# A change to a kernel

A Trainium2 kernel in raw Bass. Each change is traced through the code before it is run; then its result is given, and at the end why.

## The inputs

From the reference program:

~~~python
D_MODEL = 1024
BATCH = 1
SEQ = 256
DEPTH = 1
MIX_WIDTH = D_MODEL
POOL_WIDTH = MIX_WIDTH // 2
POOL_WINDOWS = (2, 4, 8, 16)
N_POOL_GROUPS = len(POOL_WINDOWS)
POOL_GROUP_DIM = POOL_WIDTH // N_POOL_GROUPS
ATTN_WIDTH = MIX_WIDTH - POOL_WIDTH
HEAD_DIM = 64
N_ATTN_HEADS = ATTN_WIDTH // HEAD_DIM
DILATED_BRANCHES = ((128, 1), (512, 4), (2048, 16))
ATTN_BLOCK = 128
IN_WIDTH = POOL_WIDTH + 3 * ATTN_WIDTH
N_REL_BUCKETS = 32
REL_MAX_EXACT = N_REL_BUCKETS // 2
REL_MAX_DISTANCE = 2048
N_EXPERTS = 32
TOP_K = 4
D_EXPERT = D_MODEL
SWIGLU_LIMIT = 7.0
SWIGLU_ALPHA = 1.702
MOE_BLOCK = 128
PLE_DIM = 256
NORM_EPS = 1e-6
NEG_INF = -1e30
DEPTH_2 = 2
N_A_LAYERS = DEPTH_2 // 2
N_B_LAYERS = DEPTH_2 - N_A_LAYERS
LRU_WIDTH = D_MODEL
LRU_HEADS = 8
LRU_BLOCK = LRU_WIDTH // LRU_HEADS
CONV_WIDTH = 4
LRU_C = 8.0
ATTN_HEADS = 16
ATTN_HEAD_DIM = 64
ATTN_WIDTH_2 = ATTN_HEADS * ATTN_HEAD_DIM
Q_BLOCK = 128
PEER_HEADS = 8
PEER_NKEYS = 128
PEER_TOPK = 16
PEER_QDIM = 256
def setup_inputs(seed=0):
    out = dict(first_inputs(seed))
    for name, value in second_inputs(seed + 1).items():
        if name != "x":
            out[name + "_2"] = value
    return out
def setup_inputs(seed=0):
    import zlib
    import numpy as np
    out = dict(_drawn_inputs(seed))
    spreads = {}
    factors = {'b_gate_up': 8.0,
     'b_down': 8.0,
     'g_ple': 6.614,
     'norm_mix_2': 5.139,
     'a_b_r_2': 8.0,
     'a_b_i_2': 8.0,
     'kv_norm_2': 14.609,
     'norm_ffn_2': 35.966,
     'norm_ple_2': 64.0,
     'final_norm_2': 8.045}
    for name, (base, spread) in spreads.items():
        noise = np.random.default_rng([zlib.crc32(name.encode()), seed]).standard_normal(out[name].shape)
        drawn = base * np.exp(spread * noise) if base else spread * noise
        out[name] = __import__('jax').numpy.asarray(drawn.astype(out[name].dtype))
    for name, factor in factors.items():
        out[name] = (out[name] * factor).astype(out[name].dtype)
    return out
~~~

## The kernel

This version passes the check below. Parts that the changes do not touch are left out, as marked.

~~~python
from contextlib import ExitStack
import numpy as np
import concourse.bass as bass
import concourse.mybir as mybir
F32 = mybir.dt.float32
F32R = mybir.dt.float32r
BF16 = mybir.dt.bfloat16
I32 = mybir.dt.int32
U32 = mybir.dt.uint32
ACT = mybir.ActivationFunctionType
ALU = mybir.AluOpType
AX_X = mybir.AxisListType.X
P = 128
T = 256
D = 1024
DT = D // P
# ... lines 17 to 27 left out
EXPERTS, TOP_K = 32, 4
# ... lines 29 to 39 left out
PH, PTOP, PKEYS = 8, 16, 128
# ... lines 41 to 43 left out
PICKS = UNITS * PTOP
SHARE = 2
SHARES = PTOP // SHARE
PHASES = 2 * TT
PHASE = PH * PTOP
# ... lines 49 to 78 left out
EARLY, RESIDENT = 16, 11
AHEAD = (EARLY, RESIDENT)
SCRATCH = 4096
C_IDENT, C_ONES, C_TRIU, C_NTRI, C_NONES, C_IOTA = (P * k for k in range(6))
# ... lines 83 to 94 left out
def constants():
    k, m = np.arange(P)[:, None], np.arange(P)[None, :]
    base = np.concatenate([
        k == m, np.ones((P, P)), k < m, -1.0 * (k > m), -np.ones((P, P)), np.broadcast_to(m, (P, P)),
        np.broadcast_to(np.concatenate([1.0 / np.minimum(np.arange(PAD) + 1, w) for w in POOL_WINDOWS]), (P, 4 * PAD)),
# ... lines 100 to 104 left out
    return base, np.ascontiguousarray(np.broadcast_to(mask, (P, SPAN))), hot
def plan():
    first, n = {}, 0
    for name, chunks in (
        ("w_in", 16), ("w_pool", 1), ("w_out", 8), ("ple0", 8),
# ... lines 110 to 118 left out
def ring_plan(first):
    begin, end = first["proj_0"], first["late"] + DT - 2
    slot = [n % RING if n < begin else (n - begin) % CHAIN_RING for n in range(end)]
    count = [slot[:n + 1].count(slot[n]) for n in range(end)]
    freed_by = [max((m + 1 for m in range(n) if slot[m] == slot[n]), default=0) for n in range(end)]
# ... lines 124 to 142 left out
class Tally:
    def __init__(self, eng, sem):
        self.eng, self.sem, self.n, self.turns = eng, sem, 0, 0
    def mark(self, ins):
        ins.then_inc(self.sem, 1)
        self.n += 1
        return self.n
    def wait(self, n=None):
        self.eng.wait_ge(self.sem, self.turns + (self.n if n is None else n))
    def link(self, ins):
        self.mark(ins)
        self.wait()
# ... lines 155 to 159 left out
def program(nc, io, out):
    first = plan()
    slot, slot_loads, freed_by = ring_plan(first)
    with ExitStack() as ctx:
# ... lines 164 to 167 left out
        big = sb("big", [P, BIG])
# ... lines 169 to 177 left out
        small = sb("small", [P, 4064])
# ... lines 179 to 184 left out
        nones, iota = con[:, C_NONES:C_NONES + P], con[:, C_IOTA:C_IOTA + P]
# ... lines 186 to 197 left out
        x_ready, h_ready = sem("x_ready"), sem("h_ready")
        sq_ready, ss_done, rms_ready = sem("sq_ready"), sem("ss_done"), sem("rms_ready")
        eps_ready, p_loaded = sem("eps_ready"), sem("p_loaded")
        dve_step, act_step = sem("dve_step"), sem("act_step")
        names = (
# ... lines 203 to 211 left out
            "z_done ln_ready spm_ready rc_done arg_ready w_exp a_ready o_done o_ready tile_done scored sq_tile ss_tile rt_tile gates_done sums_in sq_summed root_turned col_ready kept_used "
            "out_ready out_stored moe_step gu_used dn_used"
        ).split()
        S = {n: sem(n) for n in names}
# ... lines 216 to 218 left out
        kept_loaded = sem("kept_loaded")
# ... lines 220 to 236 left out
        probT = [hT[:, (2 + k) * SPAN:(3 + k) * SPAN] for k in range(2)]
        r_max, r_idx = small[:, 0:16], small[:, 16:32]
        r_idxf, r_nmax = small[:, 32:40], small[:, 40:42]
        r_root, r_col = small[:, 42:44], small[:, 46:48]
        r_four, r_left = small[:, 68:84], small[:, 84:148]
        r_exp, r_sum, r_rec, r_gate = small[:, 48:56], small[:, 56:58], small[:, 58:60], small[:, 60:68]
        r_bias, r_logit = small[:, 3008:3040], small[:, 160:224]
        r_hot = small[:, 256:512]
        r_mask, r_gmat = small[:, 512:576], small[:, 576:640]
        r_rank1 = small[:, 640:640 + TT * EXPERTS]
        r_cntf, r_cnt = small[0:1, 4062:4063], small[0:1, 4063:4064].bitcast(I32)
        r_gmatT = small[0:32, 1280:1280 + T]
        m_sel = small[:, 2560:2560 + TT * CAP]
        m_slots = small[:, 2048:2048 + BANK]
        m_gate = small[:, 1536:1536 + TT * P]
        m_gateT = small[:, 1792:1792 + T]
        MW = DT * CAP
        m_x = tail[:, 0:MW]
        m_h2 = tail[:, 512:512 + MW]
        m_gu = tail[:, 1024:2048]
        m_y = tail[:, 2048:2560]
        m_g, m_u, m_sig, m_h = (tail[:, 2560 + MW * k:2560 + MW * (k + 1)] for k in range(4))
        G_X, G_GU, G_Y, G_OUT = 0, 1, 3, 4
        lru = [big[:, 2 * W:3 * W], big[:, 3 * W:4 * W], mT, big[:, 0:W], big[:, W:2 * W], big[:, 3 * W:4 * W]]
        a_out = [big[:, 4 * ROW + c * D:4 * ROW + (c + 1) * D] for c in range(DT)]
        sp, edge = small[:, 0:96], small[:, 96:120]
        both_gains, sum_gains = small[:, 120:128], small[:, 128:136]
        corner, corner_part = small[:, 136:160], small[:, 160:184]
        sq_sums = small[:, 2048:2048 + T]
        w_ri = big[:, (ROWS - 1) * ROW:ROWS * ROW]
        CHAIN = 10 * ROW
        at = lambda a, n: big[:, CHAIN + a:CHAIN + a + n]
        xk, hd, hd2 = hT, xT[:, 0:D], xT[:, D:2 * D]
        k2, v2, q2 = at(0, 2 * D), at(2 * D, 2 * D), hd
        scr, gatebuf = at(4 * D, D), at(5 * D, D)
        a_buf, sp_buf, w_buf, spm_buf = at(6 * D, D), at(7 * D, D), hd2, small[:, 3520:3520 + 4 * P]
        pq2 = at(6 * D, 2 * D)
        early = [tile(spare, k, D) for k in range(3)] + [at(k * D, D) for k in (8, 9, 10, 11, -4, -3, -2, -1, 0, 1, 2, 3, 6)]
        late = [at(k * D, D) for k in range(4)]
# ... lines 276 to 282 stand in the diff
            return at[:, :, tt * P:(tt + 1) * P]
        def narrow(bank, c):
            return ps[:, bank + c // 4, (c % 4) * P:(c % 4 + 1) * P]
        keys0 = (scr, gatebuf)
        first_cols = (at(7 * D, D), small[:, 1024:2048])
        def asked(z, tt):
            return scr if z else (at(7 * D, D), mT[:, D:2 * D])[tt]
        def ask_bank(z, tt):
            return ((4, 4), (4, 0))[z][tt]
        def score_bank(z, tt):
            return ((0, 4), (4, 0))[z][tt]
        def of_tile(buf, b, tt):
# ... lines 295 to 302 stand in the diff
        cv = small[:, 1024:1024 + PICKS]
        rows_at = small[:, 1280:1280 + PICKS].bitcast(U32)
        dots, acts, coef = (small[:, 1536 + k * PICKS:1536 + (k + 1) * PICKS] for k in range(3))
        diag_at = small[:, 2304:2304 + DIAGS * SIDE]
        fold = small[:, 2816:2816 + SIDE]
        def rows(n):
            b = row_buffer(n)
            if b < ROWS:
                return big[:, b * ROW:(b + 1) * ROW]
            return ring[:, CHAIN_RING:RING, :].rearrange("p k d -> p (k d)")
        def diagonal(n):
            return diag_at[:, n % DIAGS * SIDE:(n % DIAGS + 1) * SIDE]
        def sides_of_rows():
            return slice(0, SIDE), slice(SIDE, P)
        def merged(f):
            return MERGED_BEFORE + f + 1
        def tok_bank(f):
            return (6, 0, 2, 0)[f]
        def out_bank(f):
            return (2, 4, 6, 4)[f]
        def last_bank(c):
            return (tok_bank(LAST), out_bank(LAST))[c // 4] + c % 4 // 2
        def pair_a(q):
            return (2, 0, 2, 2)[q]
        def pair_b(q):
            return (6, 4, 6, 6)[q]
        def update(q, i):
            return (0, 3, 6, 8)[q] + i
        def turn_no(q, i):
            return (0, 3, 6, 7)[q] + i
        def gains_before(q, i):
            return (0, 16, 32, 36)[q] + (0, 4, 12)[i]
        w_router = small[:, 3520:3520 + DT * EXPERTS]
        w_down_bias, w_first_proj = spare[0:EXPERTS, 2 * D:3 * D], [tail[:, 4608 + c * D:4608 + (c + 1) * D] for c in range(2)]
        def moe_slots(k, n, odd):
            if odd and k < RING_DEEP:
                return ring.rearrange("p k d -> p (k d)")[:, k * MOE_COLS:(k + n) * MOE_COLS]
            if odd and k < TWO_DEEP:
                return hs[:, (k - RING_DEEP) * MOE_COLS:(k - RING_DEEP + n) * MOE_COLS]
# ... lines 342 to 350 left out
        def _(sync):
# ... lines 352 to 361 left out
            def first_gate(cs):
                for c in cs:
                    load(first["ple0"] + c, io["w_ple_gate"][c * P:(c + 1) * P, :])
# ... lines 365 to 429 left out
            sync.dma_start(relb, io["rel_bias"]).then_inc(attn_loaded, 16)
            for n in range(3, DT):
                w_in(n)
            sync.dma_start(moe_bias, io["b_gate_up"]).then_inc(bias_loaded, 16)
            sync.dma_start(r_bias, io["b_router"].partition_broadcast(P)).then_inc(bias_loaded, 16)
            sync.dma_start(w_router, io["w_router"]).then_inc(bias_loaded, 16)
            for n in range(DT, 2 * DT):
                w_in(n)
            load(first["w_pool"], io["w_pool"], 4 * P)
            dense("w_out", io["w_out"])
            gate_up(0, False)
            down(0)
            sync.dma_start(w_down_bias, io["b_down"]).then_inc(p_loaded, 16)
            sync.dma_start(pT[:, :], io["p0"]).then_inc(p_loaded, 16)
            sync.wait_ge(S["biased"], HEADS1)
            sync.wait_ge(w_used, first["w_pool"] + 1)
            for c in range(2):
                sync.dma_start(w_first_proj[c], io["w_ple_proj"][c * P:(c + 1) * P, :]).then_inc(p_loaded, 16)
            expert_weights(0)
            sync.wait_ge(S["count_ready"], 1)
            count = sync.value_load(r_cnt, min_val=0, max_val=T)
            with ExitStack() as nest:
                for level in range(1, PASSES):
                    nest.enter_context(sync.If(count > CAP * level))
                    expert_weights(level)
            first_gate(range(DT))
            sync.wait_ge(x_ready, 8)
            for k, gate in enumerate(("w_r", "w_i")):
                sync.dma_start(w_ri[:, k * D:(k + 1) * D], io[gate]).then_inc(block_loaded, 16)
            def out_weights(part, cs):
                for c in cs:
                    sync.dma_start(a_out[c], io["a_w_out"][c * P:(c + 1) * P, :]).then_inc(a_out_loaded[part], 16)
            def keys_values(ks):
                for k in ks:
                    c, z = k % DT, k // DT
                    sync.dma_start(early[k], io["w_kv"][c * P:(c + 1) * P, z * SLOT:(z + 1) * SLOT]).then_inc(kept_loaded, 16)
            out_weights(0, range(0, 6))
            for k in range(2):
                sync.dma_start(first_cols[k], io["first_q"][k]).then_inc(first_loaded, 16)
            for z in range(2):
                sync.dma_start(keys0[z], io["sub_keys"][0][:, z * SLOT:(z + 1) * SLOT]).then_inc(block_loaded, 16)
            sync.wait_ge(S["ss_tile"], 1)
            keys_values(range(3, 7))
            dense("a_x", io["a_w_in"])
            keys_values((*range(0, 3), *range(7, EARLY)))
            for c in range(DT):
                load(first["a_y"] + c, io["a_w_in"][c * P:(c + 1) * P, SLOT:2 * SLOT])
            sync.wait_ge(S["gates_done"], 4)
            out_weights(1, range(6, DT))
            dense("wqa", io["peer_w_q"][0], 2)
            def ple_chain(q):
                if q == 0:
                    sync.wait_ge(S["tile_done"], 1)
                    sync.dma_start(pT[:, :], io["p2"][0]).then_inc(p_loaded, 16)
                for c in range(2):
                    load(first[f"proj_{q}"] + c, io["ple_w_proj"][0][c * P:(c + 1) * P, :])
                dense(f"ple_{q}", io["ple_w_gate"][0])
            w, keys = io["peer_w_q"][1], io["sub_keys"][1]
            for q in range(TT):
                ple_chain(q)
                for k in range(AHEAD[q], 2 * DT):
                    c, z = k % DT, k // DT
                    load(first[f"kv{q}"] + k - AHEAD[q],
                         io["w_kv"][c * P:(c + 1) * P, z * SLOT:(z + 1) * SLOT])
                dense(f"bq{q}", io["b_w_q"])
                dense(f"bo{q}", io["b_w_o"])
                for z in range(2):
                    for c in range(DT):
                        load(first[f"ask{z}_{q}"] + c, w[c * P:(c + 1) * P, z * SLOT:(z + 1) * SLOT])
                    load(first[f"keys{z}_{q}"], keys[:, z * SLOT:(z + 1) * SLOT])
            sync.wait_ge(w_used, first["proj_1"] + 2)
            sync.dma_start(pT[:, :], io["p2"][1]).then_inc(p_loaded, 16)
            sync.wait_ge(w_used, first["keys1_1"] + 1)
            for k in range(2 + DT):
                w = (io["ple_w_proj"] if k < 2 else io["ple_w_gate"])[1]
                c = k if k < 2 else k - 2
                if k < len(late):
                    sync.dma_start(late[k], w[c * P:(c + 1) * P, :]).then_inc(kept_loaded, 16)
                else:
                    load(first["late"] + k - len(late), w[c * P:(c + 1) * P, :])
            sync.dma_start(hd2, io["final_row"].partition_broadcast(P)).then_inc(bias_loaded, 16)
            for tt in range(TT):
                for z in range(2):
                    sync.wait_ge(S["out_ready"], 2 * tt + (2 if tt else z + 1))
                    sync.dma_start(out[tt * P:(tt + 1) * P, z * BANK:(z + 1) * BANK], scr[:, z * BANK:(z + 1) * BANK])\
                        .then_inc(S["out_stored"], 16)
            sync.wait_ge(S["out_stored"], 64)
        @block.tensor
        def _(pe):
# ... lines 519 to 525 left out
            def dense(n, src, bank, ready=None, at=0, between=None, cs=range(DT)):
                for c in cs:
                    if ready is not None:
                        pe.wait_ge(ready, at + c + 1)
# ... lines 530 to 534 left out
                    if between:
                        between(c)
            hsrc = lambda c: tile(hT, c)
# ... lines 538 to 544 left out
            dense(first["w_in"], hsrc, 0, S["u_ready"], 0, between=norms_and_bias)
            pe.wait_ge(S["row_ready"], 1)
            pe.wait_ge(rms_ready, 1)
            for c in range(DT):
                pe.wait_ge(h_ready, c + 1)
# ... lines 550 to 658 left out
            def expert_pass(level):
# ... lines 660 to 705 left out
                def mix(n):
                    pe.wait_ge(S["ytok_ready"], n + 1)
                    pe.wait_ge(S["gates_copied"], n + 1)
                    for c in range(DT // 2):
                        for side in range(2):
                            at = slice(side * CAP, (side + 1) * CAP)
                            last = pe.matmul(half(G_OUT, side * DT // 2 + c), m_y[at, c * P:(c + 1) * P], m_gateT[at, :],
                                             start=False, stop=True, skip_group_check=True)
                    last.then_inc(S["mixed"], 1)
# ... lines 715 to 722 left out
                def down(n, between=None):
# ... lines 724 to 726 left out
                    for k in range(DN_CHUNKS):
# ... lines 728 to 730 left out
                        if between and k == 1:
                            between()
# ... lines 733 to 739 left out
                def expert(e, turns=True, mixes=True, gathers=True, pair=None, odd=None):
# ... lines 741 to 747 left out
                    for c in range(DT):
# ... lines 749 to 752 left out
                            if c == TURN_AT[b] and turns:
                                turn(n - 1, b)
                        if c == SEL_AT and mixes:
                            turn_gates(n - 2)
                        if c == GATHER_AT and gathers:
                            if turns:
                                pe.wait_ge(S["taken"], n * 2)
                            gather(e + 1)
                        if c == MIX_AT and mixes:
                            mix(n - 2)
                    if turns and gathers:
                        down(n - 1)
                if level == 0:
                    pe.wait_ge(S["htok_ready"], 4)
                gather(0)
                turn_slots(0)
                expert(0, turns=False, mixes=False)
                expert(1, mixes=False)
                if level == 0:
                    pe.wait_ge(S["gmat_in"], 2)
                    for tt in range(TT):
                        last = pe.transpose(ps[0:32, 6, tt * P:(tt + 1) * P], r_gmat[:, tt * 32:(tt + 1) * 32], ident)
                    last.then_inc(S["gmat_done"], 1)
                    pe.wait_ge(p_loaded, 64)
                    pe.wait_ge(S["gmat_ready"], 1)
                    for c in range(DT):
                        pe.matmul(half(G_OUT, c), w_down_bias[:, c * P:(c + 1) * P], r_gmatT, start=(c % 2 == 0),
                                  stop=False, skip_group_check=True)
                with pe.Fori(1, EXPERTS // 2 - 1) as pair:
                    for odd in range(2):
                        expert(pair * 2 + odd, pair=pair, odd=odd)
                expert(EXPERTS - 2)
                expert(EXPERTS - 1, gathers=False)
                end = base + EXPERTS
                turn(end - 1, 0)
                down(end - 2, between=lambda: turn(end - 1, 1))
                turn_gates(end - 2)
                if level == 0:
                    first_projection(range(2, 4))
# ... lines 792 to 803 stand in the diff
                    for e in es:
                        pe.matmul(half(0, e), w_first_proj[c][:, e * P:(e + 1) * P], tile(pT, c),
                                  start=(c == 0 and e % 2 == 0), stop=(c == 1), skip_group_check=True)
            expert_pass(0)
            count = pe.value_load(r_cnt, min_val=0, max_val=T)
            with ExitStack() as nest:
                for level in range(1, PASSES):
                    nest.enter_context(pe.If(count > CAP * level))
                    if level == 1:
                        nest.callback(first_projection, range(0, 6))
                    expert_pass(level)
            def one_tile(seg, src, tt, bank, cs=range(DT), ready=None, at=0, between=()):
                for c in cs:
                    if ready is not None:
                        pe.wait_ge(ready, at + c + 1)
                    w = chunk(first[seg] + c)
                    for e in range(DT):
                        last = pe.matmul(ps[:, bank + e // 4, (e % 4) * P:(e % 4 + 1) * P], w[:, e * P:(e + 1) * P],
                                         src(c)[:, tt * P:(tt + 1) * P], start=(c == 0 and e % 4 == 0),
                                         stop=(c == DT - 1), skip_group_check=True)
                    if tt:
                        last.then_inc(w_used, 1)
                    elif c == DT - 1:
                        last.then_inc(S["tile_done"], 1)
                    for after, piece in between:
                        if c == after:
                            piece()
            def tile_sums(j):
                tt = j % TT
                pe.wait_ge(S["sq_summed"], SUMMED[j])
                pe.matmul(ps[:, sums_bank[j], 0:P], ones, sq_sums[:, tt * P:(tt + 1) * P], start=True, stop=True)\
                    .then_inc(S["ss_tile"], 1)
            def gate_inputs(k, tt):
                for h in range(DT):
                    last = pe.matmul(narrow(2 * k, h), w_ri[:, k * D + h * P:k * D + (h + 1) * P],
                                     tile(lru[0], h)[:, tt * P:(tt + 1) * P], start=True, stop=True)
                last.then_inc(S["gates_done"], 1)
# ... lines 841 to 855 stand in the diff
                pe.wait_ge(block_loaded, 32)
                pe.wait_ge(S["conv_ready"], DT)
                pe.wait_ge(S["rt_tile"], FINAL + 2)
                gate_inputs(0, 0)
                gate_inputs(1, 0)
            def second_gates():
                pe.wait_ge(S["conv_ready"], 2 * DT)
                for k in range(2):
                    pe.wait_ge(S["ri_ready"], (k + 1) * DT)
                    gate_inputs(k, 1)
            one_tile("a_x", hsrc, 1, 6, ready=h_ready, at=4 * DT,
                     between=[(1, lambda: tile_sums(FINAL)), (2, lambda: tile_sums(FINAL + 1)), (5, first_gates)])
            one_tile("a_y", hsrc, 0, 4)
            second_gates()
            def out_tile(tt, cs):
                for c in cs:
                    pe.wait_ge(S["gated_ready"], tt * DT + c + 1)
                    pe.wait_ge(a_out_loaded[c // 6], (96, 32)[c // 6])
                    for e in range(DT):
                        last = pe.matmul(ps[:, OUT_TILE_BANK[tt] + e // 4, (e % 4) * P:(e % 4 + 1) * P], a_out[c][:, e * P:(e + 1) * P],
                                         tile(mT, c)[:, tt * P:(tt + 1) * P], start=(c == 0 and e % 4 == 0),
                                         stop=(c == DT - 1), skip_group_check=True)
                    if tt:
                        last.then_inc(a_out_used, 1)
                    elif c == DT - 1:
                        last.then_inc(S["tile_done"], 1)
            def second_branch(cs):
                if cs[0] == 0:
                    pe.wait_ge(S["yg_ready"], 2)
                one_tile("a_y", hsrc, 1, 4, cs=cs)
            out_tile(0, range(DT))
            def late_chunk(k):
                if k >= len(late):
                    return chunk(first["late"] + k - len(late))
                pe.wait_ge(kept_loaded, 16 * (EARLY + len(late)))
                return late[k]
            def chain(q, t):
                tt, A, B = q % TT, pair_a(q), pair_b(q)
                n = tt + 1
# ... lines 895 to 905 left out
                def key_value(z, src, bank, cs):
                    for c in cs:
                        k = z * DT + c
                        if k < AHEAD[q]:
                            pe.wait_ge(kept_loaded, 16 * EARLY)
# ... lines 911 to 1109 left out
            def first_queries(g, cs):
                for c in cs:
                    if g == 0:
                        pe.wait_ge(h_ready, 5 * DT + c + 1)
# ... lines 1114 to 1129 left out
            def turn_root():
                pe.wait_ge(S["rt_tile"], FFN + 1)
# ... lines 1132 to 1150 left out
            for t in range(TICKS):
# ... lines 1152 to 1159 left out
                if t == FIRST_NEXT:
                    pe.wait_ge(h_ready, 7 * DT)
                if FIRST_NEXT <= t < FIRST_NEXT + DT // NEXT_CHUNKS:
                    c = (t - FIRST_NEXT) * NEXT_CHUNKS
                    one_tile("wqa", hsrc, 1, ask_bank(0, 1), cs=range(c, c + NEXT_CHUNKS))
                if t == NEXT_COPY + 1:
                    scores(0, 1)
                for tt, begin in ((0, ASK_HERE), (1, ASK_NEXT)):
# ... lines 1168 to 1171 left out
                    if begin <= t < begin + DT:
                        one_tile("wqb", hsrc, tt, ask_bank(1, tt), cs=[t - begin])
# ... lines 1174 to 1194 left out
        def _(act):
# ... lines 1196 to 1231 left out
            for j in range(4):
                act.wait_ge(x_ready, j + 1)
# ... lines 1234 to 1246 left out
            def expert_pass(level):
# ... lines 1248 to 1294 left out
                end = base + EXPERTS
                sigmoids(end - 1)
                outputs(end - 2)
                gates_out(end - 2)
                outputs(end - 1)
                gates_out(end - 1)
# ... lines 1301 to 1307 left out
            def tile_squares(buf, tt, at):
                for b in range(2):
                    act.wait_ge(x_ready, at + 2 * tt + b + 1)
                    act.activation(of_tile(buf, b, tt), of_tile(xT, b, tt), ACT.Square).then_inc(S["sq_tile"], 1)
            def tile_root(j):
# ... lines 1313 to 1315 left out
                act.activation(rs[:, tt * P:(tt + 1) * P], ps[:, sums_bank[j], 0:P], ACT.Sqrt, scale=1.0 / D, bias=bias)\
                    .then_inc(S["rt_tile"], 1)
            def tile_gates(tt):
                if tt:
                    used_through(act, "ple0", 8)
# ... lines 1321 to 1365 left out
            def chain(q, t):
# ... lines 1367 to 1390 left out
                if t == SIGMOID:
                    if q < TT:
                        used_through(act, f"ple_{q}", 8)
                    else:
                        act.wait_ge(S["kept_used"], EARLY + RESIDENT + DT)
# ... lines 1396 to 1403 left out
                if t == KEY_COPY:
                    act.wait_ge(S["kept_used"], EARLY * q + DT)
# ... lines 1406 to 1420 left out
                for g in reversed(range(GROUPS)):
                    bank, no, cols = (A, B)[g % 2], GROUPS * q + g, 4 * n * P
                    if t == HEADS + GROUP * g + SOFT:
# ... lines 1424 to 1428 left out
                        step.mark(act.activation(a, a, ACT.Exp, scale=-1.0))
# ... lines 1430 to 1453 left out
            def ending():
# ... lines 1455 to 1467 left out
                for z in range(2):
                    act.wait_ge(S["kept_used"], EARLY + RESIDENT + DT + z + 1)
# ... lines 1470 to 1506 left out
            def exps(n):
                act.wait_ge(S["cv_ready"], n + 1)
                u = n % UNITS
                e = cv[:, u * PTOP:(u + 1) * PTOP]
# ... lines 1511 to 1572 left out
        def _(dve):
            step = Tally(dve, dve_step)
            link, mark = step.link, step.mark
            def norm(k, gains, dsts=(hT,), sem_=h_ready):
# ... lines 1577 to 1582 left out
            def add_to_x(seg, chunks):
                used_through(dve, seg, chunks)
                for b in range(4):
                    dve.tensor_tensor(tile(xT, b, 512), ps[:, b, :], tile(xT, b, 512), ALU.add).then_inc(x_ready, 1)
# ... lines 1587 to 1592 left out
            def sum_squares(j, to, src, at):
                dve.wait_ge(sq_ready, at + j + 1)
                ins = dve.tensor_tensor(to, to if j > 1 else tile(src, 0, 512), tile(src, j, 512), ALU.add)
# ... lines 1596 to 1606 left out
            for c in range(DT):
                dve.tensor_tensor(tile(mT, c), tile(hT, c), rs[:, T:2 * T], ALU.mult).then_inc(h_ready, 1)
# ... lines 1609 to 1615 left out
            twice = rs[:, T:2 * T].unsqueeze(1).broadcast_to((P, 2, T))
# ... lines 1617 to 1637 left out
            def biased(h):
# ... lines 1639 to 1646 left out
                mark(dve.tensor_reduce(n[:, 4:5], p[:, 0:P], AX_X, ALU.max))
                link(dve.tensor_reduce(n[:, 5:6], p[:, P:SPAN], AX_X, ALU.max))
# ... lines 1649 to 1661 left out
            for b in range(4):
# ... lines 1663 to 1666 left out
                dve.tensor_tensor(tile(xT, b, 512), ps[:, b, :], tile(xT, b, 512), ALU.add).then_inc(x_ready, 1)
                dve.wait_ge(x_ready, b + 1)
# ... lines 1669 to 1680 left out
            i32c = iota[:, 0:EXPERTS]
            lg = lambda tt: r_logit[:, tt * 32:(tt + 1) * 32]
            top = lambda tt: r_max[:, tt * 8:tt * 8 + 8]
            four = lambda tt: r_four[:, tt * 8:tt * 8 + 8]
            left = lambda tt: r_left[:, tt * 32:(tt + 1) * 32]
            for tt in range(TT):
                mark(dve.scalar_tensor_tensor(lg(tt), ps[:, 4, tt * 32:(tt + 1) * 32], r_col[:, tt:tt + 1], r_bias,
                                              op0=ALU.mult, op1=ALU.add))
            for tt in range(TT):
                step.wait(step.n - 1)
                mark(dve.max(top(tt), lg(tt)))
            for tt in range(TT):
                step.wait(step.n - 1)
                mark(dve.tensor_copy(four(tt)[:, 0:TOP_K], top(tt)[:, 0:TOP_K]))
            for tt in range(TT):
                step.wait(step.n - 1)
                mark(dve.match_replace(left(tt), four(tt), lg(tt), -3e38))
# ... lines 1698 to 1707 left out
            def routed_gates():
                dve.wait_ge(S["rank_done"], 2)
                link(dve.tensor_reduce(r_cntf, ps[0:1, 4, 64:96], AX_X, ALU.max))
                dve.tensor_copy(r_cnt, r_cntf).then_inc(S["count_ready"], 1)
                for tt in range(TT):
                    idx = r_idx[:, tt * 8:tt * 8 + 8].bitcast(U32)
                    link(dve.max_index(idx, top(tt), lg(tt)))
                    link(dve.tensor_copy(r_idxf[:, tt * 4:tt * 4 + 4], idx[:, 0:TOP_K]))
                    for k in range(TOP_K):
                        mark(dve.tensor_scalar(r_hot[:, tt * 128 + k * 32:tt * 128 + (k + 1) * 32], i32c,
                                               r_idxf[:, tt * 4 + k:tt * 4 + k + 1], None, ALU.is_equal))
                    step.wait()
                for tt in range(TT):
# ... lines 1721 to 1727 left out
                    for k in range(1, TOP_K):
                        ins = dve.scalar_tensor_tensor(gm, hot_k(k), gate[:, k:k + 1], gm, op0=ALU.mult, op1=ALU.add)
# ... lines 1730 to 1734 left out
            def expert_pass(level):
                base = EXPERTS * level
                def gates(e):
# ... lines 1738 to 1741 left out
                    for tt in range(TT):
                        moe.mark(dve.tensor_scalar(twice(m_gate[:, tt * P:(tt + 1) * P]),
                                                   iota[:, 0:CAP].unsqueeze(1).broadcast_to((P, 2, CAP)),
                                                   float(level * CAP + 1), r_rank1[:, bass.ds(e + tt * EXPERTS, 1)],
                                                   ALU.add, ALU.is_equal))
# ... lines 1747 to 1751 left out
                def select(e):
# ... lines 1753 to 1755 left out
                    for tt in range(TT):
                        ins = dve.tensor_scalar(m_sel[:, tt * CAP:(tt + 1) * CAP], iota[:, 0:CAP],
                                                float(level * CAP + 1), r_rank1[:, bass.ds(e + tt * EXPERTS, 1)],
                                                ALU.add, ALU.is_equal)
                    ins.then_inc(S["sel_ready"], 1)
                def hidden(e, to=m_h):
                    n = e + base
                    for b in range(2):
# ... lines 1764 to 1770 left out
                        bias = lambda k: moe_bias[:, bass.ds(e * 16 + k, 4)].unsqueeze(2).broadcast_to((P, 4, CAP))
# ... lines 1772 to 1821 left out
            for tt in range(TT):
                for b in range(2):
                    dve.tensor_tensor(of_tile(xT, b, tt), wide_tile(G_OUT, b, tt), of_tile(xT, b, tt), ALU.add)\
                        .then_inc(x_ready, 1)
            def sum_weighted(j):
# ... lines 1827 to 1829 left out
                for c in range(DT):
# ... lines 1831 to 1833 left out
                    else:
                        ins = dve.scalar_tensor_tensor(at, sq, w, at, op0=ALU.mult, op1=ALU.add)
# ... lines 1836 to 1839 left out
            def sum_blocks(j):
# ... lines 1841 to 1845 left out
                dve.tensor_reduce(sq_sums[:, tt * P:(tt + 1) * P], blocks[:, tt * P:(tt + 1) * P, :], AX_X, ALU.add)\
                    .then_inc(S["sq_summed"], 1)
            def tile_norm(j, gain, move_x=False):
                tt = j % TT
                here, at = slice(tt * P, (tt + 1) * P), slice(T + tt * P, T + (tt + 1) * P)
                dve.wait_ge(S["rt_tile"], j + 1)
                link(dve.reciprocal(rs[:, at], rs[:, here]))
                for c in range(DT):
                    dst = xT if move_x else hT
                    ins = dve.scalar_tensor_tensor(tile(dst, c)[:, here], tile(xT, c)[:, here], gain(c), rs[:, at],
                                                   op0=ALU.mult, op1=ALU.mult)
                    if not move_x:
                        ins.then_inc(h_ready, 1)
                    elif c % 4 == 3:
                        ins.then_inc(x_ready, 1)
            def gated_embed(tt):
                for b in range(2):
# ... lines 1863 to 1865 left out
                    dve.tensor_tensor(of_tile(xT, b, tt), m, of_tile(xT, b, tt), ALU.add).then_inc(x_ready, 1)
# ... lines 1867 to 1870 left out
            mark(dve.tensor_tensor(both_gains, g_final, norm_mix, ALU.mult))
# ... lines 1872 to 1899 left out
            def conv(tt):
# ... lines 1901 to 1903 left out
                else:
                    dve.wait_ge(S["tile_done"], 2)
                    for b in range(2):
                        ends = ps[:, 4 + b, :].rearrange("p (c t) -> p c t", c=4)[:, :, P - 3:P]
                        mark(dve.tensor_copy(edge[:, 12 * b:12 * b + 12].rearrange("p (c t) -> p c t", c=4), ends))
                marks = [mark(dve.tensor_scalar(tile(lru[0], c)[:, here], narrow(4 + 2 * tt, c), col("conv_w", 3 * DT + c),
                                                col("conv_b", c), ALU.mult, ALU.add)) for c in range(DT)]
                for back in range(1, CONV):
                    w = lambda c: col("conv_w", (3 - back) * DT + c)
                    for c in range(DT):
                        step.wait(marks[c])
                        rest = tile(lru[0], c)[:, tt * P + back:(tt + 1) * P]
                        ins = dve.scalar_tensor_tensor(rest, narrow(4 + 2 * tt, c)[:, 0:P - back], w(c), rest,
                                                       op0=ALU.mult, op1=ALU.add)
                        if tt or back < CONV - 1:
                            marks[c] = mark(ins)
# ... lines 1920 to 1927 left out
            def corners():
                three = lambda x: x.rearrange("p (c t) -> p c t", c=DT)
                conv_w = PARAMS["conv_w"][0]
                for back in range(3, 0, -1):
                    w = par[:, conv_w + (3 - back) * DT:conv_w + (4 - back) * DT].unsqueeze(2).broadcast_to((P, DT, back))
# ... lines 1933 to 1939 left out
            def opened(tt):
                for b in range(2):
                    dve.wait_ge(S["ri_ready"], (2 * tt + 1) * DT + 4 * b + 4)
                    u = of_tile(lru[3], b, tt)
                    mark(dve.tensor_tensor(u, u, of_tile(lru[0], b, tt), ALU.mult))
# ... lines 1945 to 1955 left out
            def scanned(tt, b):
# ... lines 1957 to 1961 left out
                if tt:
                    begin, part = u[:, :, 0:1], corner_part[:, 0:4].unsqueeze(2)
                    link(dve.tensor_tensor(part, of_tile(lru[4], b, 1)[:, :, 0:1], of_tile(lru[0], b, 0)[:, :, P - 1:P], ALU.mult))
                    link(dve.tensor_tensor(begin, begin, part, ALU.add))
                for c in range(4 * b, 4 * b + 4):
                    mark(dve.tensor_tensor_scan(tile(lru[0], c)[:, here], tile(lru[4], c)[:, here], tile(lru[3], c)[:, here],
# ... lines 1968 to 1982 left out
            def add_recurrent(tt):
# ... lines 1984 to 1987 left out
                for b in range(2):
                    dve.tensor_tensor(of_tile(xT, b, tt), ps[:, OUT_TILE_BANK[tt] + b, :].rearrange("p (c t) -> p c t", c=4),
                                      of_tile(xT, b, tt), ALU.add).then_inc(x_ready, 1)
            add_recurrent(0)
            for c in range(DT):
                dve.wait_ge(x_ready, 16 + c // 4 + 1)
                dve.tensor_scalar(tile(hT, c)[:, 0:P], tile(xT, c)[:, 0:P], col("norm_ffn", c), None, ALU.mult)\
                    .then_inc(h_ready, 1)
            sum_blocks(FFN)
            for b in range(2):
                scanned(1, b)
            def token_factor():
                dve.wait_ge(S["root_turned"], 1)
                link(dve.reciprocal(r_tok, ps[:, 7, P:P + 1]))
                link(dve.tensor_scalar(r_neg, r_tok, -1.0, None, ALU.mult))
            def top16(vals, idx, src, tmp):
                link(dve.max(vals[:, 0:8], src))
                mark(dve.max_index(idx[:, 0:8], vals[:, 0:8], src))
                link(dve.match_replace(tmp, vals[:, 0:8], src, -3e38))
                link(dve.max(vals[:, 8:16], tmp))
                link(dve.max_index(idx[:, 8:16], vals[:, 8:16], tmp))
            def best_keys(n, half_):
                f, hp = n // PH, 2 * (n % PH) + half_
                if f == 0:
                    dve.wait_ge(S["scored"], 5 if hp >= DT else group_of(hp) + 1)
                    bank = score_bank(1, 0) + hp % 8 // 4 if hp >= DT else FIRST_SCORE_BANK[group_of(hp)]
                    src = ps[:, bank, (hp % 4) * P:(hp % 4 + 1) * P]
                else:
                    dve.wait_ge(S["scores_kept"], 4 * (f - 1) + 2 * (hp // 8) + 2)
                    src = mT[:, hp * P:(hp + 1) * P]
                at = slice(half_ * PTOP, (half_ + 1) * PTOP)
                top16(sv[:, at], si[:, at], src, p_tmp)
            def best_pairs(n):
                u = n % UNITS
                vals = cv[:, u * PTOP:(u + 1) * PTOP]
                mark(dve.tensor_copy(sif, si))
                a = sv[:, 0:PTOP].unsqueeze(2).broadcast_to((P, PTOP, PTOP))
                b = sv[:, PTOP:2 * PTOP].unsqueeze(1).broadcast_to((P, PTOP, PTOP))
                link(dve.tensor_tensor(cand.rearrange("p (a b) -> p a b", a=PTOP), a, b, ALU.add))
                top16(vals, ci, cand, cand2)
                dve.tensor_scalar(p_nmax[:, u:u + 1], vals[:, 0:1], r_neg if n < PH else -1.0, None, ALU.mult)\
                    .then_inc(S["cv_ready"], 1)
# ... lines 2030 to 2044 stand in the diff
            def choose(n, piece):
                if piece < 2:
                    best_keys(n, piece)
                elif piece == 2:
                    best_pairs(n)
                else:
                    rows_of(n)
            def share(f, t):
                u = f * PH + t // SHARES
                u16 = u % UNITS
                if t == 0:
                    dve.wait_ge(S["tok_ready"], f + 1)
                tok = ps[:, tok_bank(f):tok_bank(f) + 2, :].rearrange("p b d -> p (b d)")
                for i, begin in enumerate(parts(f, t)):
                    n = f * TICKS + t + i
                    first_row = (f * TICKS + t) * SHARE + begin
                    size = SHARE // len(parts(f, t))
                    at = slice(first_row % PICKS, first_row % PICKS + size)
                    for k in range(first_row, first_row + size):
                        dve.wait_ge(rows_loaded[row_buffer(k)], 16 * ROW_COUNT[k])
                        r = rows(k)[:, 0:D]
                        ins = dve.scalar_tensor_tensor(r, r, 1.0, tok, op0=ALU.mult, op1=ALU.mult,
                                                       accum_out=dots[:, k % PICKS:k % PICKS + 1])
                        if by_tanh(f, t):
                            mark(ins)
                    if by_tanh(f, t):
                        step.wait()
                        link(dve.scalar_tensor_tensor(g_arg, dots[:, at], GELU_CUBE, dots[:, at], op0=ALU.mult, op1=ALU.mult))
                        dve.scalar_tensor_tensor(g_arg, g_arg, 1.0, dots[:, at], op0=ALU.add, op1=ALU.mult)\
                            .then_inc(S["dots_ready"], 1)
                    else:
                        ins.then_inc(S["dots_ready"], 1)
                    if t % SHARES == 0:
                        dve.wait_ge(S["cv_exp"], u + 1)
                        link(dve.reciprocal(p_rec[:, u16:u16 + 1], p_sum[:, u16:u16 + 1]))
                        if by_tanh(f, t):
                            link(dve.tensor_scalar(p_rec[:, u16:u16 + 1], p_rec[:, u16:u16 + 1], 0.5, None, ALU.mult))
                    if by_tanh(f, t):
                        mark(dve.scalar_tensor_tensor(g_rest, dots[:, at], p_rec[:, u16:u16 + 1], cv[:, at],
                                                      op0=ALU.mult, op1=ALU.mult))
                    for which, piece in chosen(f, t):
                        choose(which, piece)
# ... lines 2087 to 2125 left out
            mask2 = triu.unsqueeze(1).broadcast_to((P, 4, P))
            def chain(q, t):
# ... lines 2128 to 2133 left out
                def add(bank):
                    for z in range(2):
                        ins = dve.tensor_tensor(halves(x, z), ps[:, bank + z, :], halves(x, z), ALU.add)
# ... lines 2137 to 2160 left out
                if t == GATED:
                    for z in range(2):
                        dve.wait_ge(S["gate_kept"], 2 * q + z + 1)
                        link(dve.tensor_tensor(halves(gatebuf, z), ps[:, B + z, :], halves(gatebuf, z), ALU.mult))
                        ins = dve.tensor_tensor(halves(x, z), halves(gatebuf, z), halves(x, z), ALU.add)
# ... lines 2166 to 2178 left out
                if t == VALUE_KEEP:
                    if q:
                        used_through(dve, f"kv{q}", 16 - RESIDENT)
                    else:
                        dve.wait_ge(S["kept_used"], EARLY)
# ... lines 2184 to 2238 left out
        def _(pool):
# ... lines 2240 to 2242 left out
            pool.dma_start(toeplitz, bias_rows.unsqueeze(1).broadcast_to((HEADS1, P, SPAN))).then_inc(S["toep_loaded"], 16)
# ... lines 2244 to 2250 left out
            for n in range(2 * UNITS):
                pool.wait_ge(S["idx_ready"], n + 1)
                for k in range(n * PTOP, (n + 1) * PTOP):
# ... lines 2254 to 2325 left out
~~~

## The check

Each version is built for the chip and then run in the instruction-level simulator with its race detector on. The run must end, and the outputs must be finite and agree with the reference within bounds. A version can fail by a data race, a semaphore race, a deadlock, NaN or inf, wrong values, a read of memory that it has not written, or a refusal by the build. The simulator fills memory that was never written with NaN and refuses most reads of bytes that still belong to an earlier tile.

## Change 1, to the kernel above

~~~diff
--- before.py
+++ after.py
@@ -276,7 +276,7 @@
         g_arg, g_rest = (small[:, 3456 + SHARE * k:3456 + SHARE * (k + 1)] for k in range(2))
         ss, rt, rr = (small[:, 3400 + 16 * k:3416 + 16 * k] for k in range(3))
         PLE, LRU, FINAL, FFN = 0, 2, 4, 6
-        sums_bank = (7, 6, 4, 6, 0, 1, 7, 4)
+        sums_bank = (3, 6, 4, 6, 0, 1, 7, 4)
         SUMMED = {LRU: 1, LRU + 1: 2, FINAL: 3, FINAL + 1: 4, FFN: 5, FFN + 1: 6}
         def wide_tile(bank, b, tt):
             at = ps[:, bank + 2 * b:bank + 2 * b + 2, :].rearrange("p k (h t) -> p (k h) t", h=2)
@@ -295,8 +295,8 @@
             return buf.rearrange("p (c t) -> p c t", c=DT)[:, 4 * b:4 * b + 4, tt * P:(tt + 1) * P]
         sv, si, sif = small[:, 0:32], small[:, 32:64].bitcast(U32), small[:, 64:96]
         cand, cand2, p_tmp = small[:, 96:352], small[:, 352:608], small[:, 608:736]
-        ci, cc, ccf = small[:, 736:752].bitcast(U32), small[:, 3008:3040].bitcast(U32), small[:, 3040:3072]
-        pick = small[:, 3072:3328].bitcast(BF16)
+        ci, cc, ccf = small[:, 736:752].bitcast(U32), small[:, 752:768].bitcast(U32), small[:, 768:784]
+        pick = small[:, 784:912].bitcast(BF16)
         i12, e_row = small[:, 912:944], small[:, 944:960]
         p_sum, p_rec, p_nmax = (small[:, 960 + k * UNITS:960 + (k + 1) * UNITS] for k in range(3))
         r_tok, r_neg = small[:, 1008:1009], small[:, 1009:1010]
@@ -792,12 +792,14 @@
                 mix(end - 2)
                 last_down(end - 1)
                 if level == 0:
-                    first_projection(range(4, 6))
+                    first_projection(range(4, 5))
                 turn_gates(end - 1)
+                if level == 0:
+                    first_projection(range(5, 6))
+                mix(end - 1)
                 if level == 0:
                     pe.wait_ge(S["taken"], 2 * EXPERTS)
                     first_projection(range(0, 2))
-                mix(end - 1)
             def first_projection(es):
                 pe.wait_ge(p_loaded, 64)
                 for c in range(2):
@@ -841,15 +843,18 @@
             def plain_sums(j):
                 tt = j % TT
                 pe.wait_ge(S["sq_tile"], 2 * j + 2)
-                pe.wait_ge(x_ready, 8)
+                if tt:
+                    pe.wait_ge(x_ready, 8)
                 for c in range(DT):
                     last = pe.matmul(ps[:, sums_bank[j], 0:P], ones, tile(mT, c)[:, tt * P:(tt + 1) * P],
                                      start=(c == 0), stop=(c == DT - 1))
                 last.then_inc(S["ss_tile"], 1)
-            first_projection(range(6, DT))
+            def last_projection():
+                pe.wait_ge(S["rt_tile"], 1)
+                first_projection(range(6, DT))
             plain_sums(PLE)
             plain_sums(PLE + 1)
-            one_tile("ple0", hsrc, 0, 4, ready=h_ready, at=DT)
+            one_tile("ple0", hsrc, 0, 4, ready=h_ready, at=DT, between=[(1, last_projection)])
             one_tile("ple0", hsrc, 1, 6, ready=h_ready, at=2 * DT, between=[(3, lambda: tile_sums(LRU))])
             one_tile("a_x", hsrc, 0, 4, ready=h_ready, at=3 * DT, between=[(3, lambda: tile_sums(LRU + 1))])
             def first_gates():
@@ -2030,15 +2035,17 @@
             def rows_of(n):
                 u = n % UNITS
                 pk = pick.rearrange("p (k i) -> p k i", i=PTOP)
-                place = iota[:, 0:PTOP].unsqueeze(1).broadcast_to((P, 2 * PTOP, PTOP))
-                mark(dve.tensor_scalar(cc[:, 0:PTOP], ci, 4, None, ALU.logical_shift_right))
-                link(dve.tensor_scalar(cc[:, PTOP:2 * PTOP], ci, 15, None, ALU.bitwise_and))
-                link(dve.tensor_copy(ccf, cc))
-                link(dve.tensor_tensor(pk, ccf.unsqueeze(2).broadcast_to((P, 2 * PTOP, PTOP)), place, ALU.is_equal))
-                ids = sif.rearrange("p (w i) -> p w i", w=2).unsqueeze(2).broadcast_to((P, 2, PTOP, PTOP))
-                four = pick.rearrange("p (w k i) -> p w k i", w=2, i=PTOP)
-                link(dve.tensor_tensor(four, four, ids, ALU.mult))
-                link(dve.tensor_reduce(i12, pk, AX_X, ALU.add))
+                place = iota[:, 0:PTOP].unsqueeze(1).broadcast_to((P, PTOP, PTOP))
+                for which in range(2):
+                    if which == 0:
+                        link(dve.tensor_scalar(cc, ci, 4, None, ALU.logical_shift_right))
+                    else:
+                        link(dve.tensor_scalar(cc, ci, 15, None, ALU.bitwise_and))
+                    link(dve.tensor_copy(ccf, cc))
+                    link(dve.tensor_tensor(pk, ccf.unsqueeze(2).broadcast_to((P, PTOP, PTOP)), place, ALU.is_equal))
+                    ids = sif[:, which * PTOP:(which + 1) * PTOP].unsqueeze(1).broadcast_to((P, PTOP, PTOP))
+                    link(dve.tensor_tensor(pk, pk, ids, ALU.mult))
+                    link(dve.tensor_reduce(i12[:, which * PTOP:(which + 1) * PTOP], pk, AX_X, ALU.add))
                 link(dve.scalar_tensor_tensor(e_row, i12[:, 0:PTOP], float(PKEYS), i12[:, PTOP:2 * PTOP],
                                               op0=ALU.mult, op1=ALU.add))
                 dve.tensor_copy(rows_at[:, u * PTOP:(u + 1) * PTOP], e_row).then_inc(S["idx_ready"], 1)
~~~

### Trace

1. The diff in order.
 - `sums_bank[0]` goes from 7 to 3, so `plain_sums(PLE)` and its Sqrt move to PSUM bank 3.
 - `cc`, `ccf` and `pick` shrink to 16, 16 and 128 fp32 columns, at `small` 752:768, 768:784 and 784:912.
 - The end of `expert_pass` splits `first_projection(range(4, 6))` around `turn_gates(end - 1)`. It also moves `mix(end - 1)` ahead of the `taken` wait and of `first_projection(range(0, 2))`.
 - `plain_sums` drops `x_ready >= 8` for tile 0. `first_projection(range(6, DT))` moves behind `rt_tile >= 1`, inside `one_tile("ple0", ..., 0, ...)` after chunk 1.
 - `rows_of` runs as two trips over 16-wide buffers.

2. Do the new small ranges collide? `p_tmp` ends at 736, `ci` is 736:752, `cc` 752:768, `ccf` 768:784, `pick` 784:912, and `i12` begins at 912. `pick` is 128 fp32 columns, bitcast to 256 BF16, which equals 16*16. The ranges abut without overlap, and 3008:3328 merely loses users.

3. `rows_of`, trip 0: `cc` = `ci` >> 4, then `ccf`, `pk` one-hot against `place`, times `sif[:, 0:16]`, reduced to `i12[:, 0:16]`. Trip 1 uses `ci & 15`, `sif[:, 16:32]` and `i12[:, 16:32]`. Could trip 1 overwrite `cc`, `ccf` or `pk` under a reader? Each instruction is a `link`, which marks and waits for its own completion, so every reader has finished. `sif` comes from the `mark(dve.tensor_copy(sif, si))` in `best_pairs`, and later links wait on the running total. Key numbers are below 128 and exact in BF16. `cc` keeps U32 for the shift and the mask. The last reduce is linked before `e_row`. The arithmetic is unchanged.

4. Split projection. With `half(0, e)` laid out two per bank, e=4 and e=5 share bank 2. The call for e=4 has start=True at c=0, which clears the bank's written-bits, and then accumulates c=1. The call for e=5 never starts: at c=0 its columns have clear bits and are overwritten, and at c=1 they accumulate. Does `turn_gates` between them disturb bank 2? Its body is left out. In the passing order it followed the completed e=4,5 results, which had to survive it, so it does not write those columns. The sums come out as before.

5. Moving `mix(end - 1)` earlier: it waits on `ytok_ready` and `gates_copied`, which ACT produces from `last_down` and `turn_gates`, both issued before it. The `taken` wait concerns bank 0, and its producers were issued before. No cycle appears among the printed lines.

6. Bank 3 for the tile 0 sum. Bank 3 is `G_Y`, whose readers are ACT `outputs` and `gates_out`; `mix(end - 1)` waits for `ytok_ready` and `gates_copied`, so those copies are done. DVE's additions read banks 4 to 7, so dropping `x_ready >= 8` for tile 0 meets no shared bank, and the data are covered by `sq_tile >= 2`. Tile 1 in bank 6 keeps the `x_ready >= 8` wait.

7. e=6,7 also lie in bank 3, e=6 over the columns the sum used. The projection now waits `S["rt_tile"] >= 1`, which is the Sqrt reading that bank, and e=6 starts afresh. Its consumer comes after `tile_done` 1, incremented at c=7 of the same `one_tile`, later on PE. The Trainium skill (TensorE page) states that matmuls start and complete in program order, so that covers the reader. The `rt_tile` wait needs `ss_tile` 1, already issued: no deadlock.

8. What else relied on the projection's old position? It reads `tile(pT, c)` and `w_first_proj[c]`. `pT` is refilled by sync after `tile_done >= 1`, which still follows the projection on PE. That read is protected.

9. `w_first_proj` is `tail[:, 4608 + c * D:4608 + (c + 1) * D]`, columns 4608 to 6656 of `tail`. On sync, after the `x_ready` 8 loads, stand `sync.wait_ge(S["ss_tile"], 1)` and `keys_values(range(3, 7))`, which writes `early[3..6]` = `at(8*D)` to `at(12*D)`. Formerly PE ran `first_projection(range(6, DT))` and only then `plain_sums(PLE)`, whose last matmul raises `ss_tile` to 1. The wait therefore proved that the last read of `w_first_proj` was finished. Now `ss_tile` 1 is raised first, then comes the Sqrt, then `rt_tile` 1, then the projection. The wait proves nothing about it.

10. Does `tail` overlap `at(8*D)..at(12*D)`? Its definition is left out, so the layout can only be weighed. `CHAIN` is 10*ROW. `a_out` takes 8*D from 4*ROW, and `early` begins at `at(-4 * D)`; with ROW = 2*D these abut at 16*D, and `at(0)` is 20*D. One expert needs 16*D for gate/up and 8*D for down, 24*D in all, which ends at `at(4 * D)`. A `tail` starting there puts `w_first_proj` at `at(8.5*D)..at(10.5*D)`, inside `early[3..5]`. It also puts `m_x`, `m_gu` and some of the other MoE scratch under `keys0` at 4*D and 5*D and `first_cols[0]` at 7*D, which sync loads on `x_ready` 8 alone, after the MoE. That fits the waits: the blocks needing only the MoE done are loaded first, and those under the projection weights stand behind `ss_tile`.

11. Is there another purpose for that wait? `ss_tile` 1 adds, beyond `x_ready` 8, the tile 0 squares, the sum reading `mT`, and the old projection. Neither `mT` nor `ones` is named at `at(8*D)`. Pacing of traffic would also explain it, so the overlap remains an inference, though a close one.

12. Following it: once `ss_tile` is 1, sync issues the DMA into `early[3]`. PE meanwhile needs Sqrt, `tile_norm(PLE)`, h_ready 9 and 10 and two chunks before it reads `w_first_proj`. Nothing orders the DMA writes behind that read. If the DMA lands first, e=6,7 are computed with key/value weights, but the detector meets the unordered pair before the values are compared.

13. Weighing: the DVE rewrite, the bank move and the split projection close. The riskiest item is the moved read of `w_first_proj` against `keys_values(range(3, 7))`, whose only guard, `ss_tile >= 1`, now precedes the read. The forecast is a data race, with a pass remaining if `tail` lies elsewhere.

Verdict before the run: it fails with a data race (chance of passing: 24 in 100).

### Result

The version failed with a data race.

~~~text
RaceCondition: Single-core race (core 0)
READ(big) without proper synchronization with prior op WRITE(big) that updates kept_loaded to 32, but this READ only waited on kept_loaded >= 0. The prior op is SDMA packets on HWDGE queue of SP (qSPDynamicHW) engines 0,1,2,3,4,5,6,7,8,9,10,11,12,13,14,15 (#254 on engine 0).
Prior Instruction I-1296 :  SP DMACopy out=[dt.float32@big_set+29696:[[32768, 128], [1, 1024]]] in=[dt.float32@in_w_kv_set+1048576:[[2048, 128], [1, 1024]]] queue=qSPDynamicHW mode=Copy oob_is_err=True cce_op=AluOpType.bypass single_packet=False ant_dge_precooked=True  update:S[kept_loaded]+=16
Current Instruction I-4651 :  PE Matmult wait:S[p_loaded]>=64 out=[dt.float32@ps_set+1536:[[4096, 128], [1, 256]]] in=[dt.float32@pT_set:[[512, 128], [1, 256]], dt.float32@big_set+29952:[[32768, 128], [1, 128]]] start_tensor_calc=True stop_tensor_calc=False tile_size=(128, 128) tile_position=(0, 0) 
~~~

## Trying a fix

Steps 9 to 12 found it. The SP write at 29696 is `early[4]`, `at(9 * D)`; the PE read at 29952 is `w_first_proj[0]` for e=6. These offsets confirm step 10's overlap. Sync needs a signal raised after `last_projection`; `tile_done` 1 is one, on the same engine.

~~~diff
--- before.py
+++ after.py
@@ -469,5 +469,5 @@
             for z in range(2):
                 sync.dma_start(keys0[z], io["sub_keys"][0][:, z * SLOT:(z + 1) * SLOT]).then_inc(block_loaded, 16)
-            sync.wait_ge(S["ss_tile"], 1)
+            sync.wait_ge(S["tile_done"], 1)
             keys_values(range(3, 7))
             dense("a_x", io["a_w_in"])
~~~

`tile_done` 1 rises at chunk 7 of the first `one_tile`, after the projection at chunk 1, so the DMAs into `early[3]` to `early[6]` follow its reads. The `ple0` loads stand before this wait on sync, so no cycle appears. Later increments come in order from PE, which keeps the count safe. The main risk is a second fault in left-out lines around bank 3 or the reused `small` columns. Chance of passing: 86 in 100.

The patched version passed the check.

The pass confirms that `tile_done` 1 orders these DMAs behind the projection's reads; the patched version was not run on a chip. The patch cures the fault but adds more order than needed: it also waits for chunks 2 to 7 of the first `ple0` tile. It rules out any overlap of all four key/value loads with that work. The printed lines show no second place to mend.

## Why change 1 failed

A wait alone protects a buffer from a refill only if the last read of the old bytes is ordered before the increment that the wait counts. Before the change, PE issued the projection ahead of `plain_sums(PLE)`, and its matmuls complete in order, so `ss_tile` 1 proved those reads finished. The rule comes from the code and the message. A chip would be exposed too: the Trainium skill (architecture page) calls unsynchronised access to shared memory a real hazard. No run showed wrong values.

The trace in hindsight. The forecast was right, by the right cause. Step 9 decided it: `ss_tile` 1 no longer follows the last `w_first_proj` read. A detail of step 12 misleads.

Step 12 names `early[3]`, columns 28672 to 29696, as the first DMA issued; the e=6,7 reads fall at 29952 to 30208 and 30976 to 31232, in `early[4]` and `early[5]`. The `early[3]` DMA alone could not alter e=6,7.

Step 10 guessed the base of `tail`, whose definition is left out; the message bears out `at(4 * D)`, which settles step 11's doubt about overlap. Steps 4 to 6 leaned on unseen bodies of `turn_gates` and the ACT `outputs`, and step 7 on a consumer whose wait is left out; the patched version keeps those edits and met no error in the simulator.

To carry over. When an instruction that reads a buffer moves past the increment of a semaphore, find every wait on that semaphore and check whether a write behind it overwrites the bytes read, aliases under other names included, with nothing else to order it after the read.
